# A change to a kernel

A Trainium2 kernel in Tile. Each change is traced through the code before it is run; then its result is given, and at the end why.

## The inputs

From the reference program:

~~~python
D_MODEL = 1024
BATCH = 1
SEQ = 2048
DEPTH = 1
GRID_W = 64
CTX_LEN = 256
D_MIX = D_MODEL
C_CONV = D_MIX // 2
CONV_K = 31
N_HEADS = 8
QK_NOPE = 64
QK_ROPE = 32
V_DIM = 64
Q_LORA = 384
KV_LORA = 256
D_FF = 2816
FFN_K = 3
Q_BLOCK = 128
ROPE_THETA = 10000.0
LN_EPS = 1e-5
ALPHA = (2 * DEPTH) ** 0.25
BETA = (8 * DEPTH) ** -0.25
D_IN = 2 * C_CONV + Q_LORA + KV_LORA + QK_ROPE
SOFTMAX_SCALE = (QK_NOPE + QK_ROPE) ** -0.5
kernel_name = 'hybrid_conformer_mla_convffn_prefix_ctx'
_drawn_inputs = setup_inputs
def setup_inputs(seed: int = 0) -> dict:
    key = jax.random.key(seed)
    ks = jax.random.split(key, 32)
    L = DEPTH
    def nrm(k, shape, s):
        return s * jax.random.normal(k, shape, jnp.float32)
    return {
        'x': nrm(ks[0], (BATCH, SEQ, D_MODEL), 1.0),
        'c': nrm(ks[1], (BATCH, D_MODEL), 1.0),
        'ctx': nrm(ks[2], (BATCH, CTX_LEN, D_MODEL), 1.0),
        'c_ctx': nrm(ks[3], (D_MODEL,), 1.0),
        'w_ada': nrm(ks[4], (L, D_MODEL, 6 * D_MODEL), D_MODEL ** -0.5),
        'b_ada': nrm(ks[5], (L, 6 * D_MODEL), 0.02),
        'w_in': nrm(ks[6], (L, D_MODEL, D_IN), D_MODEL ** -0.5),
        'conv_dw_w': nrm(ks[7], (L, CONV_K, C_CONV), CONV_K ** -0.5),
        'conv_dw_b': nrm(ks[8], (L, C_CONV), 0.02),
        'conv_ln_g': 1.0 + nrm(ks[9], (L, C_CONV), 0.05),
        'conv_ln_b': nrm(ks[10], (L, C_CONV), 0.02),
        'q_norm_g': 1.0 + nrm(ks[11], (L, Q_LORA), 0.05),
        'w_uq': nrm(ks[12], (L, Q_LORA, N_HEADS * (QK_NOPE + QK_ROPE)), Q_LORA ** -0.5),
        'kv_norm_g': 1.0 + nrm(ks[13], (L, KV_LORA), 0.05),
        'w_ukv': nrm(ks[14], (L, KV_LORA, N_HEADS * (QK_NOPE + V_DIM)), KV_LORA ** -0.5),
        'w_o': nrm(ks[15], (L, D_MIX, D_MODEL), BETA * D_MIX ** -0.5),
        'b_o': nrm(ks[16], (L, D_MODEL), 0.02),
        'ln1_g': 1.0 + nrm(ks[17], (L, D_MODEL), 0.05),
        'ln1_b': nrm(ks[18], (L, D_MODEL), 0.02),
        'w_up': nrm(ks[19], (L, D_MODEL, 2 * D_FF), D_MODEL ** -0.5),
        'ffn_dw_w': nrm(ks[20], (L, FFN_K, 2 * D_FF), FFN_K ** -0.5),
        'ffn_dw_b': nrm(ks[21], (L, 2 * D_FF), 0.02),
        'w_down': nrm(ks[22], (L, D_FF, D_MODEL), BETA * D_FF ** -0.5),
        'b_down': nrm(ks[23], (L, D_MODEL), 0.02),
        'ln2_g': 1.0 + nrm(ks[24], (L, D_MODEL), 0.05),
        'ln2_b': nrm(ks[25], (L, D_MODEL), 0.02),
    }
def setup_inputs(seed=0):
    import zlib
    import numpy as np
    out = dict(_drawn_inputs(seed))
    spreads = {}
    factors = {'ctx': 8.0,
     'c_ctx': 3.424,
     'b_ada': 3.515,
     'conv_dw_b': 8.0,
     'conv_ln_g': 7.313,
     'conv_ln_b': 37.085,
     'q_norm_g': 8.0,
     'w_uq': 3.331,
     'kv_norm_g': 8.0,
     'b_o': 5.384,
     'ln1_b': 2.825,
     'ffn_dw_b': 7.625,
     'b_down': 5.432,
     'ln2_b': 2.812}
    for name, (base, spread) in spreads.items():
        noise = np.random.default_rng([zlib.crc32(name.encode()), seed]).standard_normal(out[name].shape)
        drawn = base * np.exp(spread * noise) if base else spread * noise
        out[name] = __import__('jax').numpy.asarray(drawn.astype(out[name].dtype))
    for name, factor in factors.items():
        out[name] = (out[name] * factor).astype(out[name].dtype)
    return out
~~~

## The kernel

This version passes the check below. Parts that the changes do not touch are left out, as marked.

~~~python
import math
from contextlib import ExitStack
import numpy as np
import concourse.bass as bass
import concourse.tile as tile
from concourse import mybir
from concourse.masks import make_identity
from concourse._compat import with_exitstack
F32 = mybir.dt.float32
F32R = mybir.dt.float32r
F16 = mybir.dt.float16
AF = mybir.ActivationFunctionType
ALU = mybir.AluOpType
AX = mybir.AxisListType
PSUM = bass.MemoryType.PSUM
DRAM = bass.MemoryType.DRAM
P = 128
D = 1024
KB = D // P
SEQ = 2048
NT = SEQ // P
CTX = 256
NKEY = CTX + SEQ
NKB = NKEY // P
CONVC = 512
CK = 31
HALO = CK // 2
NH = 8
QL = 384
KVL = 256
FF = 2816
NF = FF // P
EPS = 1e-5
ALPHA = 2.0 ** 0.25
SCALE = 96.0 ** -0.5
SHIFT = 14.0 * math.log(2.0)
HT = SEQ // 2
HW = HT + 2
US = HW // 3
PC = 256
PC3 = 320
DRS = ((4, 4, 3, 3), (2, 2, 1, 2), (0, 0, 0, 0))
DRQ = (5, 17)
DR = (0, 0, 0, 0, 1, 1, 1)
SUB = 384
HP = 400
# ... lines 47 to 54 stand in the diff
def layer(ctx, tc, t, out):
    nc = tc.nc
    V, S, G, T = nc.vector, nc.scalar, nc.gpsimd, nc.tensor
    dma = nc.sync.dma_start
    gdma = nc.gpsimd.dma_start
    def pool(es, name, bufs=1, space=None, side=None):
        kw = {"space": space} if space is not None else {}
        if side is not None:
            kw["side"] = side
        if space is None or space == PSUM:
            kw["reuse_waits"] = "tile"
        return es.enter_context(tc.tile_pool(name=name, bufs=bufs, **kw))
    def sub_lo(eng, lo, full, hi):
        eng.tensor_tensor(lo, full, hi.bitcast(F32), op=ALU.subtract)
    def mm3(ps, lh, ll, rh, rl, first, last):
        T.matmul(ps, lhsT=lh, rhs=rh, start=first, stop=False)
        T.matmul(ps, lhsT=lh, rhs=rl, start=False, stop=False)
        T.matmul(ps, lhsT=ll, rhs=rh, start=False, stop=last)
    const = pool(ctx, "const")
    dram = pool(ctx, "dram", space=DRAM)
    ident = const.tile([P, P], F32, name="ident")
    make_identity(nc, ident)
    mhalf = const.tile([P, 8], F32, name="mhalf")
    G.memset(mhalf, -0.5)
    ones = const.tile([P, P], F32, name="ones")
    G.memset(ones, 1.0)
# ... lines 81 to 95 left out
    d_q = dram.tile([NH, P, SEQ], F32, name="d_q")
    d_k = dram.tile([4, P, NKEY], F32, name="d_k")
    d_conv = dram.tile([4, P, SEQ], F32, name="d_conv")
    d_h2 = dram.tile([KB, P, SEQ], F32, name="d_h2")
    d_r2 = dram.tile([SEQ, D], F32, name="d_r2")
    d_attn = dram.tile([SEQ, NH, 64], F32, name="d_attn")
    d_vv = dram.tile([NH, P, NKB, 130], F16, name="d_vv")
    d_vec = dram.tile([2, P, D], F32, name="d_vec")
    d_v = dram.tile([4, P, SEQ], F32, name="d_v")
    d_act = dram.tile([NF, P, SEQ], F32, name="d_act")
    d_res = dram.tile([SEQ, 512], F32, name="d_res")
    def rstd_of(pl, var_ap, n=1):
        r = pl.tile([P, n], F32, tag="rstd", name="rstd", bufs=6)
        V.tensor_scalar(r, var_ap, EPS, None, op0=ALU.add)
        G.tensor_tensor(r, r, mhalf[:, 0:n], op=ALU.pow)
        return r
    def bn(pl, src, nchunk, mv):
        st = pl.tile([P, nchunk, 6], F32, tag="bnst", name="bnst", bufs=4)
        w = 512
        for i in range(nchunk):
            V.bn_stats(st[:, i, :], src[:, i * w:(i + 1) * w])
        V.bn_aggr(mv, st)
    e1 = ExitStack()
    ps1 = pool(e1, "ps1", space=PSUM)
    def ptile(name):
        return ps1.tile([P, 512], F32, tag="a", name=name, bufs=8)
    s2 = const.tile([P, KB, 2], F32, name="s2")
    S.activation(s2, c_col, AF.Silu)
    rst = const.tile([P, NT + 2], F32, name="rst")
    conv_es = ExitStack()
    cvp = pool(conv_es, "cvp", side="left")
    e2 = ExitStack()
    p1 = pool(e2, "p1", side="right")
    ew = ExitStack()
    pw = pool(ew, "pw", side="left")
# ... lines 131 to 135 left out
    def x_load(n):
        src = t["ctx"][(n - NT) * P:(n - NT + 1) * P, :] if n >= NT else t["x"][n * P:(n + 1) * P, :]
        xts[n] = p1.tile([P, D], F32, tag="xt", name="xt", bufs=3)
        dma(xts[n], src)
    def x_stats(n):
        bn(p1, xts[n], 2, mvx[:, n, :])
        V.tensor_scalar(rst[:, n:n + 1], mvx[:, n, 1:2], EPS, None, op0=ALU.add)
        G.tensor_tensor(rst[:, n:n + 1], rst[:, n:n + 1], mhalf[:, 0:1], op=ALU.pow)
    def x_norm(n):
        V.tensor_scalar(xts[n], xts[n], mvx[:, n, 0:1], rst[:, n:n + 1], op0=ALU.subtract, op1=ALU.mult)
    tx = {}
    def t_x(n):
        tx[n] = [ptile("xtr"), ptile("xtr")]
        for k in range(KB):
            T.transpose(tx[n][k // 4][:, (k % 4) * P:(k % 4 + 1) * P], xts[n][:, k * P:(k + 1) * P], ident)
    man1 = ExitStack()
# ... lines 152 to 157 left out
    def mod_rows(c0, ps):
        pt = ptile("padt")
        mrow = p1.tile([2, 512], F32, tag="f", name="mrow", bufs=1)
        S.copy(mrow, ps[0:2, :])
        yield
        for i in range(4):
            T.transpose(pt[:, 2 * i:2 * i + 2], mrow[:, i * P:(i + 1) * P], ident[0:2, 0:2])
        b0 = c0 // P
        V.tensor_tensor(mod[:, b0:b0 + 4, :], pt[:, 0:8].rearrange("p (n two) -> p n two", two=2),
                        bada_col[:, b0:b0 + 4].unsqueeze(2).to_broadcast([P, 4, 2]), op=ALU.add)
        yield
    mr = None
    dacc = [cvp.tile([P, 512], F32, tag="cy", name="dacc", bufs=4) for _ in range(2)]
    for c0 in (0, 512, 1024):
        ps = ptile("pada")
        for k in range(KB):
            w = t2k("wada")
            dma(w, t["w_ada"][k * P:(k + 1) * P, c0:c0 + 512])
            T.matmul(ps[0:2, :], lhsT=s2[:, k, :], rhs=w, start=(k == 0), stop=(k == KB - 1))
            if mr is not None and k == 1:
                next(mr)
                mr = None
            if k % 3 == 2:
                kd = c0 // 512 * 2 + k // 3
                if kd < KB:
                    w = cvp.tile([P, 512], F32, tag="ctm", name="wadad", bufs=2)
                    dma(w, t["w_ada"][kd * P:(kd + 1) * P, 1536:2048])
                    for m in range(2):
                        if kd == 0:
                            V.tensor_scalar(dacc[m], w, s2[:, kd, m:m + 1], None, op0=ALU.mult)
                        else:
                            V.scalar_tensor_tensor(dacc[m], w, s2[:, kd, m:m + 1], dacc[m], op0=ALU.mult, op1=ALU.add)
        mr = mod_rows(c0, ps)
        next(mr)
# ... lines 192 to 196 left out
    for kd in range(6, KB):
        w = cvp.tile([P, 512], F32, tag="ctm", name="wadad", bufs=2)
        dma(w, t["w_ada"][kd * P:(kd + 1) * P, 1536:2048])
        for m in range(2):
            V.scalar_tensor_tensor(dacc[m], w, s2[:, kd, m:m + 1], dacc[m], op0=ALU.mult, op1=ALU.add)
    t_x(order[1])
    pt = ptile("padt")
    for i in range(4):
        for m in range(2):
            T.matmul(pt[:, 2 * i + m:2 * i + m + 1], lhsT=dacc[m][:, i * P:(i + 1) * P], rhs=ones[:, 0:1], start=True, stop=True)
# ... lines 207 to 212 left out
    def w_in_ld():
        for nm, c0, w, pl, alt in WIN:
            for hk in range(2):
                rows = slice(hk * 512, (hk + 1) * 512)
# ... lines 217 to 236 left out
    bg = []
    def drip(n):
        for _ in range(n):
            while bg:
                r = next(bg[0], None)
                if r is None:
                    bg.pop(0)
                    continue
                break
    def flush():
        while bg:
            drip(1)
# ... lines 249 to 254 left out
    def ada_bg():
        nxt = ada_ld(0)
        yield 1
        fin = None
        for q in range(8):
            acc = cvp.tile([P, 512], F32, tag="cy", name="macc", bufs=4)
            for hk in range(2):
                w = nxt
                if 2 * q + hk + 1 < 16:
                    nxt = ada_ld(2 * q + hk + 1)
# ... lines 265 to 274 left out
        for _ in range(2):
# ... lines 276 to 304 left out
        for _ in range(4):
# ... lines 306 to 309 left out
        for _ in range(4):
# ... lines 311 to 330 left out
    def conv_bg(groups, cvp, ptile, pc):
        vn = None
        for g in groups:
            need = min(4 * g + 4, NT - 1)
# ... lines 335 to 359 left out
            for tk in range(8):
# ... lines 361 to 379 left out
                if 0 <= i < 4:
# ... lines 381 to 383 left out
                    tok = g * 512 + i * P
# ... lines 385 to 387 left out
    def evac_x(n):
        m = 1 if n >= NT else 0
        f = p1.tile([P, KB, P], F32, tag="f", name="f", bufs=1)
        for k in range(KB):
            S.activation(f[:, k, :], tx[n][k // 4][:, (k % 4) * P:(k % 4 + 1) * P], AF.Identity,
                         scale=mod[:, 8 + k, m:m + 1], bias=mod[:, k, m:m + 1])
# ... lines 394 to 401 left out
    def mm_tok(name, n, w):
        ps = ptile(name)
        wh, wl = win[name]
# ... lines 405 to 467 left out
    for _ in range(4):
# ... lines 469 to 486 left out
    fw = const.tile([P, 44, 3], F32, name="fw")
    dma(fw, t["ffn_w"])
    fb = col("ffn_b", 44)
    for q in range(NTT + 1):
        n = order[q] if q < NTT else -1
        pv_ = order[q - 1] if q >= 1 else -1
# ... lines 493 to 553 left out
            wqr = [p3w.tile([P, 1024], F32, tag="wq", name="wq", bufs=3) for _ in range(3)]
# ... lines 555 to 655 left out
    for _ in range(5):
# ... lines 657 to 735 left out
    NCH, CW = 6, 1152
    ep = ExitStack()
    pso = pool(ep, "pso", space=PSUM)
    pss = pool(ep, "pss", space=PSUM)
    ewp = ExitStack()
# ... lines 741 to 746 left out
    def scores(u):
# ... lines 748 to 753 left out
        for a in range(NCH):
            ps = pss.tile([P, 512], F32, tag="s", name="s", bufs=7)
# ... lines 756 to 762 left out
    def exps(sl, mx):
        ph = at.tile([P, 2, NKEY], F16, tag="ph", name="ph", bufs=PB[1])
        p32s = []
        for hf in range(2):
            p32 = at.tile([P, CW], F32, tag="p32", name="p32", bufs=PB[0])
            for a in range(3):
                S.activation(p32[:, a * SUB:(a + 1) * SUB], sl[hf * 3 + a][:, :SUB], AF.Exp, scale=SCALE,
                             bias=mx[:, NCH + 1:NCH + 2])
# ... lines 771 to 791 left out
        for kb in range(NKB):
# ... lines 793 to 816 left out
    g1b = wpa.tile([P, D], F32, name="g1b")
# ... lines 818 to 833 left out
    def conv_split(cf, ch, cl, eng):
        S.copy(ch, cf)
        sub_lo(eng, cl, cf, ch)
    ys = {}
    def y_conv(tt, ch, cl):
        ys[tt] = [pss.tile([P, 512], F32, tag="s", name="y", bufs=7) for _ in range(2)]
        for c in range(2):
            sl = slice(c * 512, (c + 1) * 512)
            for k in range(4):
                mm3(ys[tt][c], ch[:, k, :], cl[:, k, :], woh[k][:, sl], wol[k][:, sl], k == 0, False)
    def y_attn(tt, ah, al):
        for c in range(2):
            sl = slice(c * 512, (c + 1) * 512)
            for k in range(4):
                mm3(ys[tt][c], ah[:, k, :], al[:, k, :], woh[4 + k][:, sl], wol[4 + k][:, sl], False, k == 3)
# ... lines 849 to 851 left out
    st, ex, pts = {}, {}, {}
# ... lines 853 to 856 left out
    for u in range(NU + LAG + 1):
        h, qt = divmod(u, NT)
        if u < NU:
            if h + 1 < NH and 1 <= qt <= KC:
                kl.append(k_load(h + 1, qt - 1, d_k))
            if h == 0 and KC + 1 <= qt <= 2 * KC:
                kl.append(k_load(1, qt - KC - 1, None))
            if qt % 4 == 0 and u + 4 < NU:
                ql_ = q_load(*divmod(u // 4 + 1, 4))
# ... lines 866 to 868 left out
            if u == WU - 2:
                dma(g1b, d_vec[0])
            if WU <= u < WU + 32 and u % 4 == 0:
                wo_ld((u - WU) // 8, (u - WU) // 4 % 2, wpa, 1)
            if u in (NU - 6, NU - 4):
                tt = (u - NU + 6) // 2
                early[tt] = atk.tile([P, 4, P], F32, tag="qst", name="cf", bufs=1)
                dma(early[tt], d_conv[:, :, tt * P:(tt + 1) * P].rearrange("j p n -> p j n"))
            if u >= NU - 12 and u % 3 == 0 and len(wraw) < 4:
# ... lines 878 to 880 left out
                wraw[k] = rw[:, (k % 2) * D:(k % 2 + 1) * D]
                dma(wraw[k], t["w_o"][k * P:(k + 1) * P, :])
            st = scores(u)
        if u - 1 in ex:
            pts[u - 1] = splits(*ex.pop(u - 1))
        w = u - LAG
        if u == NU:
            e4.close()
            e5 = ExitStack()
            wpb = pool(e5, "wpb", side="left")
        if u in (NU, NU + 2):
            y_conv((u - NU) // 2, *early[(u - NU) // 2])
        if w in pts:
            po = values(w, pts.pop(w))
        if w >= 1 and w % 4 == 0:
            combine(w - 1)
        if u < NU:
            ph, p32s = exps(*st)
# ... lines 899 to 902 left out
            if qt >= 2 and kl:
                k_split(*kl.pop(0))
            if qt % 4 == 1 and u + 4 < NU:
                qs_[u // 4 + 1] = q_split(ql_)
            if WU <= u < WU + 32 and u % 4 == 2:
                wo_split((u - WU) // 8, (u - WU) // 4 % 2, wpa, G)
            if u in (NU - 5, NU - 3):
# ... lines 910 to 912 left out
                conv_split(early[tt], e_hl[:, 0, tt], e_hl[:, 1, tt], G)
                early[tt] = (e_hl[:, 0, tt], e_hl[:, 1, tt])
        elif w < NU:
            evac(w, po)
            wo_split(4 + u - NU, 0, wpb, V)
            wo_split(4 + u - NU, 1, wpb, G)
    e4k.close()
    ec3 = ExitStack()
    c3p = pool(ec3, "c3p", side="right")
    xr, cfs, ats, ach, chs, nrm = {}, {}, {}, {}, {}, {}
    def w5_ldx(tt):
        xr[tt] = wpb.tile([P, D], F32, tag="x", name="x", bufs=3)
        dma(xr[tt], t["x"][tt * P:(tt + 1) * P, :])
    def w5_ld(tt):
        ats[tt] = wpb.tile([P, 384], F32, tag="at_", name="at_", bufs=2)
        dma(ats[tt], d_attn[tt * P:(tt + 1) * P, 0:6, :].rearrange("p h d -> p (h d)"))
    def w5_ldc(tt):
        cfs[tt] = wpb.tile([P, 4, P], F32, tag="cf", name="cf", bufs=2)
        dma(cfs[tt], d_conv[:, :, tt * P:(tt + 1) * P].rearrange("j p n -> p j n"))
    def w5_x(tt):
        S.activation(xr[tt], xr[tt], AF.Identity, scale=stats_m[:, tt, 0:1], bias=stats_m[:, tt, 1:2])
        G.tensor_tensor(xr[tt], xr[tt], g1b, op=ALU.add)
    def w5_conv(tt):
        h = wpb.tile([P, 4, P], F32R, tag="ch", name="ch", bufs=2)
        l = wpb.tile([P, 4, P], F32R, tag="cl", name="cl", bufs=2)
        conv_split(cfs.pop(tt), h, l, G)
        chs[tt] = (h, l)
    def w5_atr(tt):
        p = pso.tile([P, 512], F32, tag="o", name="otr", bufs=1)
        for j in range(4):
            T.transpose(p[:, j * P:(j + 1) * P], ats[tt][:, j * P:(j + 1) * P] if j < 3 else oh7[:, tt, :], ident)
        return p
    def w5_at(tt, p):
        h = wpb.tile([P, 4, P], F32R, tag="ah", name="ah", bufs=2)
        l = wpb.tile([P, 4, P], F32R, tag="al", name="al", bufs=2)
        pv = p.rearrange("p (j n) -> p j n", j=4)
        S.copy(h, pv)
        V.tensor_tensor(l, pv, h.bitcast(F32), op=ALU.subtract)
        ach[tt] = (h, l)
    def w5_res(tt):
        x = xr[tt]
        st_ = wpb.tile([P, 2, 6], F32, tag="bnst", name="bnst", bufs=2)
        mv = wpb.tile([P, 2], F32, tag="mv", name="mv", bufs=2)
        for c in range(2):
            sl = slice(c * 512, (c + 1) * 512)
            V.tensor_tensor(x[:, sl], ys[tt][c], x[:, sl], op=ALU.add)
            V.bn_stats(st_[:, c, :], x[:, sl])
        V.bn_aggr(mv, st_)
        ys.pop(tt)
        r = rstd_of(wpb, mv[:, 1:2])
        nb = wpb.tile([P, 1], F32, tag="nb", name="nb", bufs=2)
        V.scalar_tensor_tensor(nb, mv[:, 0:1], -1.0, r, op0=ALU.mult, op1=ALU.mult)
        nrm[tt] = (r, nb)
    def w5_norm(tt):
        x = xr[tt]
        r, nb = nrm.pop(tt)
        S.activation(x, x, AF.Identity, scale=r, bias=nb)
        dma(d_r2[tt * P:(tt + 1) * P, :], x)
    def w5_htr(tt):
        ps = []
        for hf in range(2):
            p = pss.tile([P, 512], F32, tag="s", name="htr", bufs=7)
            for j in range(4):
                k = hf * 4 + j
                T.transpose(p[:, j * P:(j + 1) * P], xr[tt][:, k * P:(k + 1) * P], ident)
            ps.append(p)
        return ps
    def w5_h2(tt, ps):
        h2 = wpb.tile([P, KB, P], F32, tag="h2", name="h2", bufs=1)
        for k in range(KB):
# ... lines 983 to 988 stand in the diff
    for c in range(2):
        dma(bos[c], t["b_o"][c * 512:(c + 1) * 512].partition_broadcast(P))
    w5_ldx(0)
    w5_ld(1)
    for c in range(2):
        G.tensor_tensor(g1b[:, c * 512:(c + 1) * 512], g1b[:, c * 512:(c + 1) * 512], bos[c], op=ALU.mult)
    w5_at(0, w5_atr(0))
    w5_x(0)
    nc_ = 2
    for tt in range(NT + 1):
# ... lines 999 to 1004 stand in the diff
        if tt + 1 < NT:
            w5_ldx(tt + 1)
        if tt + 2 < NT:
            w5_ld(tt + 2)
        if 2 <= tt < NT:
            y_conv(tt, *chs.pop(tt))
        if tt >= 1:
            w5_res(tt - 1)
        if 2 <= tt + 1 < NT:
            w5_conv(tt + 1)
        if tt >= 1:
            w5_norm(tt - 1)
        if tt + 1 < NT:
            w5_x(tt + 1)
        drip(W5D[0])
        if tt + 1 < NT:
            ap_ = w5_atr(tt + 1)
        if tt < NT:
            y_attn(tt, *ach.pop(tt))
        drip(W5D[1])
        if tt + 1 < NT:
            w5_at(tt + 1, ap_)
        if tt >= 1:
            hp_ = w5_htr(tt - 1)
        if tt >= 1:
            w5_h2(tt - 1, hp_)
        drip(W5D[2])
# ... lines 1032 to 1178 stand in the diff
            if j == 0:
                S.copy(v2(e1t), pv_(ps))
            else:
                V.tensor_tensor(v2(adds[j][0]), pv_(ps), v2(adds[j][1]), op=ALU.add)
            if j == 4:
# ... lines 1184 to 1200 stand in the diff
                yt["b"] = fx.tile([P, HT], F32, tag="yb", name="yb", bufs=1)
                conv3(half, NF + f, cb, yt["b"])
            def f1():
                yt["a"] = fx.tile([P, HT], F32, tag="ya", name="ya", bufs=2)
                conv3(half, f, ca, yt["a"])
            def f2():
                S.activation(yt["a"], yt["a"], AF.Silu)
            def f3():
                V.tensor_tensor(yt["a"], yt["a"], yt["b"], op=ALU.mult)
                dma(d_act[f, :, half * HT:(half + 1) * HT], yt["a"])
            return [f0, f1, f2, f3]
        tail = fin()
    for fn in tail:
# ... lines 1214 to 1281 stand in the diff
        S.activation(acc, acc, AF.Identity, scale=r, bias=nb)
# ... lines 1283 to 1292 stand in the diff
    def acc_mk(tt):
        acc, res = accs[tt]
# ... lines 1295 to 1344 stand in the diff
def _tables():
    tok = np.arange(SEQ)
    inv = np.power(np.float32(10000.0), -np.arange(8, dtype=np.float32) / np.float32(8.0)).astype(np.float32)
    row = (tok // 64).astype(np.float32)
    colm = (tok % 64).astype(np.float32)
    ang = np.concatenate([row[:, None] * inv, colm[:, None] * inv], axis=-1)
    cs, sn = np.cos(ang), np.sin(ang)
    rot = np.stack([cs, sn], axis=1).reshape(NT, P, 2, 16).transpose(1, 0, 2, 3)
    one = np.ones((64, SEQ), np.float32)
    rope = np.concatenate([cs.T, cs.T, sn.T, sn.T], axis=0)
    qtab = np.stack([np.concatenate([one, rope]), np.concatenate([rope, one])])
    return np.ascontiguousarray(rot, dtype=np.float32), np.ascontiguousarray(qtab, dtype=np.float32)
def arrays_of(inputs):
    f = {k: np.asarray(v) for k, v in inputs.items()}
    a = {}
    a["x"] = f["x"].reshape(SEQ, D)
    a["ctx"] = f["ctx"].reshape(CTX, D)
    a["c_cols"] = np.stack([f["c"].reshape(KB, P), f["c_ctx"].reshape(KB, P)], axis=-1).transpose(1, 0, 2)
    a["w_ada"] = f["w_ada"][0]
    a["b_ada"] = _cols(f["b_ada"], 48)
    a["b_ada_row"] = f["b_ada"].reshape(6 * D)
# ... lines 1366 to 1381 left out
    a["b_o"] = f["b_o"].reshape(D)
    a["ln1_g"] = _cols(f["ln1_g"], KB)
    a["ln1_b"] = _cols(f["ln1_b"], KB)
    a["ln1_g_row"] = f["ln1_g"].reshape(D)
    a["ln1_b_row"] = f["ln1_b"].reshape(D)
    a["w_up"] = f["w_up"][0].reshape(KB, P, 2 * NF, P).transpose(2, 1, 0, 3)
    a["ffn_w"] = f["ffn_dw_w"][0].reshape(3, 2 * NF, P).transpose(2, 1, 0)
    a["ffn_b"] = _cols(f["ffn_dw_b"], 2 * NF)
    a["w_down"] = f["w_down"][0]
    a["b_down"] = f["b_down"].reshape(D)
    a["ln2_g"] = f["ln2_g"].reshape(D)
    a["ln2_b"] = f["ln2_b"].reshape(D)
    a["rot"], a["qtab"] = _tables()
    return {k: np.ascontiguousarray(v) for k, v in a.items()}
def kernel(**inputs):
# ... lines 1397 to 1402 left out
    out = nc.dram_tensor("out_0", (SEQ, D), F32, kind="ExternalOutput").ap()
# ... lines 1404 to 1406 left out
    return np.asarray(r.results[0]["out_0"]).reshape(1, SEQ, D)
~~~

## The check

Each version is built for the chip and then run in the instruction-level simulator with its race detector on. The run must end, and the outputs must be finite and agree with the reference within bounds. A version can fail by a data race, a semaphore race, a deadlock, NaN or inf, wrong values, a read of memory that it has not written, or a refusal by the build. The simulator fills memory that was never written with NaN and refuses most reads of bytes that still belong to an earlier tile. Tile gives a tile its slot at its first write; tiles of one tag take their slots in the order in which the code first writes them, while other ready work may be reordered; a deadlock over slots is found when the kernel is built.

## Change 1, to the kernel above

~~~diff
--- before.py
+++ after.py
@@ -47,8 +47,9 @@
 PB = (4, 4, 3)
 KN = (640, 832, 4)
 LFB = 4
-WQB = 11
+WQB = 9
 RNG = 6
+FRB = 6
 W5C = 11
 W5D = (2, 2, 0)
 @with_exitstack
@@ -983,6 +984,131 @@
             S.activation(h2[:, k, :], ps[k // 4][:, (k % 4) * P:(k % 4 + 1) * P], AF.Identity, scale=G_c[:, k:k + 1], bias=B_c[:, k:k + 1])
         dma(d_h2[:, :, tt * P:(tt + 1) * P].rearrange("k p n -> p k n"), h2)
         xr.pop(tt)
+    HC = 516
+    HB = HC // 2
+    NPR = 7
+    OPS = ("b11", "t2", "b21", "t3", "t1", "t4", "b22")
+    hop = {}
+    def f_tile(nm):
+        return fr.tile([P, HC], F32, tag="f", name=nm, bufs=FRB)
+    def h_tile(i, nm):
+        pl = fr if i < 2 else fh
+        return (pl.tile([P, 4, HC], F32R, tag=f"hh{i}", name=nm + "h", bufs=1),
+                pl.tile([P, 4, HC], F32R, tag=f"hl{i}", name=nm + "l", bufs=1))
+    NEED = {"b11": ((0, 0),), "t2": ((0, 0), (0, 1), (1, 1)), "b21": ((1, 0),), "t3": ((0, 1), (1, 1)),
+            "t1": ((0, 0), (0, 1)), "t4": ((0, 0), (0, 1), (1, 0), (1, 1)), "b22": ((1, 1),)}
+    def fill(half, which):
+        need = [q for q in ((0, 1), (1, 1), (0, 0), (1, 0)) if any(q in NEED[o] for o in which)]
+        def load(kk):
+            b = {}
+            for kb, nb in need:
+                f = f_tile("fb")
+                r0 = nb * HC + (-1 if half == 0 else SEQ + 1 - 2 * HC)
+                r1 = r0 + HC
+                a0, a1 = max(r0, 0), min(r1, SEQ)
+                if a0 > r0:
+                    G.memset(f[:, 0:a0 - r0], 0.0)
+                if a1 < r1:
+                    G.memset(f[:, HC - (r1 - a1):], 0.0)
+                dma(f[:, a0 - r0:a1 - r0], d_h2[kb * 4 + kk, :, a0:a1])
+                b[kb, nb] = f
+            return b
+        b = load(0)
+        yield
+        for o in which:
+            hop[half, o] = h_tile(OPS.index(o), "o")
+        def put(o, src, eng):
+            hh, hl = hop[half, o]
+            S.copy(hh[:, kk, :], src)
+            sub_lo(eng, hl[:, kk, :], src, hh[:, kk, :])
+        for kk in range(4):
+            if "b11" in which:
+                put("b11", b[0, 0], G)
+            if "b21" in which:
+                put("b21", b[1, 0], G)
+            if "b22" in which:
+                put("b22", b[1, 1], G)
+            if "t3" in which:
+                t3 = f_tile("t3")
+                V.tensor_tensor(t3, b[1, 1], b[0, 1], op=ALU.subtract)
+            if "t2" in which or "t1" in which:
+                V.tensor_tensor(b[0, 1], b[0, 1], b[0, 0], op=ALU.subtract)
+                V.tensor_tensor(b[1, 1], b[1, 1], b[0, 1], op=ALU.subtract)
+            if "t4" in which:
+                V.tensor_tensor(b[1, 0], b[1, 0], b[1, 1], op=ALU.subtract)
+            if "t1" in which:
+                put("t1", b[0, 1], V)
+                put("t4", b[1, 0], V)
+            if "t2" in which:
+                put("t2", b[1, 1], V)
+            if "t3" in which:
+                put("t3", t3, V)
+            if kk < 3:
+                b = load(kk + 1)
+            yield
+    raws, wsp = {}, {}
+    WOP = ("a11", "s2", "a12", "s3", "s1", "a22", "s4")
+    def w_tile(nm):
+        return fr.tile([P, 4, P], F32, tag="wq", name=nm, bufs=WQB)
+    def w_ld(f):
+        r = {}
+        for nm, blk, kb in (("a11", f, 0), ("a21", NF + f, 0), ("a22", NF + f, 1), ("a12", f, 1)):
+            r[nm] = w_tile(nm)
+            dma(r[nm], t["w_up"][blk, :, kb * 4:kb * 4 + 4, :])
+        return r
+    def w_sum(r, j):
+        if j == 0:
+            r["s1"] = w_tile("s1")
+            V.tensor_tensor(r["s1"], r["a21"], r["a22"], op=ALU.add)
+        elif j == 1:
+            r["s2"] = w_tile("s2")
+            V.tensor_tensor(r["s2"], r["s1"], r["a11"], op=ALU.subtract)
+        elif j == 2:
+            r["s3"] = w_tile("s3")
+            V.tensor_tensor(r["s3"], r["a11"], r["a21"], op=ALU.subtract)
+        elif j == 3:
+            r["s4"] = w_tile("s4")
+            V.tensor_tensor(r["s4"], r["a12"], r["s2"], op=ALU.subtract)
+    def w_split(r, j):
+        w = r[WOP[j]]
+        h = fr.tile([P, 4, P], F32R, tag="wuh", name="wuh", bufs=RNG)
+        l = fr.tile([P, 4, P], F32R, tag="wul", name="wul", bufs=RNG)
+        S.copy(h, w)
+        sub_lo(G, l, w, h)
+        return h, l
+    def prod(j, half, wp_, ps):
+        wh, wl = wp_
+        hh, hl = hop[half, OPS[j]]
+        for k in range(4):
+            for n, (lw, rx) in enumerate(((wh, hh), (wh, hl), (wl, hh))):
+                for s_ in range(2):
+                    T.matmul(ps[:, s_, :HB], lhsT=lw[:, k, :], rhs=rx[:, k, s_ * HB:(s_ + 1) * HB],
+                             start=(k == 0 and n == 0), stop=(k == 3 and n == 2))
+    def cps(nm):
+        return ps6.tile([P, 2, 512], F32, tag="c", name=nm, bufs=4)
+    def pv_(ps):
+        return ps[:, :, :HB]
+    def v2(ap):
+        return ap.rearrange("p (s n) -> p s n", s=2)
+    def eu(nm):
+        return fx.tile([P, HC], F32, tag=nm, name=nm, bufs=1)
+    def conv3(half, blk, c, y):
+        o = 1 if half == 0 else HT - (SEQ + 1 - 2 * HC)
+        S.activation(y, c[:, o:o + HT], AF.Identity, scale=fw[:, blk, 1:2], bias=fb[:, blk:blk + 1])
+        a = 1 if half == 0 else 0
+        V.scalar_tensor_tensor(y[:, a:], c[:, o - 1 + a:o - 1 + HT], fw[:, blk, 0:1], y[:, a:], op0=ALU.mult, op1=ALU.add)
+        z = HT - 1 if half == 1 else HT
+        V.scalar_tensor_tensor(y[:, :z], c[:, o + 1:o + 1 + z], fw[:, blk, 2:3], y[:, :z], op0=ALU.mult, op1=ALU.add)
+    def first_prep():
+        for _ in fill(0, ("b11", "t2")):
+            yield 1
+        raws[0] = w_ld(0)
+        yield 1
+        for j in range(4):
+            w_sum(raws[0], j)
+        for j in range(RNG):
+            wsp[0, j] = w_split(raws[0], j)
+            yield 1
     bg.append(conv_bg((3,), c3p, lambda nm: pss.tile([P, 512], F32, tag="s", name=nm, bufs=7), PC3))
     w5_ld(0)
     bos = [wpb.tile([P, 512], F32, tag="cf", name="bo", bufs=2) for _ in range(2)]
@@ -999,6 +1125,10 @@
         if tt == W5C:
             flush()
             ec3.close()
+            e6 = ExitStack()
+            fr = pool(e6, "fr", side="right")
+        if tt == W5C + 1:
+            bg.append(first_prep())
         while nc_ < NT and nc_ <= tt + 2 and (nc_ < 12 or tt >= W5C):
             w5_ldc(nc_)
             nc_ += 1
@@ -1032,147 +1162,74 @@
     e5.close()
     ewp.close()
     ep.close()
-    e6 = ExitStack()
-    fu = pool(e6, "fu", side="right")
+    flush()
+    e9 = ExitStack()
+    fh = pool(e9, "fh", side="left")
+    ps6 = pool(e9, "ps6", space=PSUM)
     e7 = ExitStack()
-    fx = pool(e7, "fx", side="right")
-    ps6 = pool(e7, "ps6", space=PSUM)
-    HC = 516
-    HB = HC // 2
-    NPR = 7
-    OPS = ("b11", "t2", "b21", "t3", "t1", "t4", "b22")
-    hop = {}
-    def f_tile(nm):
-        return fx.tile([P, HC], F32, tag="f", name=nm, bufs=8)
-    def fill(half, which):
-        for o in which:
-            i = OPS.index(o)
-            hop[half, o] = (fu.tile([P, 4, HC], F32R, tag=f"hh{i}", name="hh", bufs=1),
-                            fu.tile([P, 4, HC], F32R, tag=f"hl{i}", name="hl", bufs=1))
-        for kk in range(4):
-            b = {}
-            for kb in range(2):
-                for nb in range(2):
-                    f = f_tile(f"b{kb}{nb}")
-                    r0 = nb * HC + (-1 if half == 0 else SEQ + 1 - 2 * HC)
-                    r1 = r0 + HC
-                    a0, a1 = max(r0, 0), min(r1, SEQ)
-                    if a0 > r0:
-                        G.memset(f[:, 0:a0 - r0], 0.0)
-                    if a1 < r1:
-                        G.memset(f[:, HC - (r1 - a1):], 0.0)
-                    dma(f[:, a0 - r0:a1 - r0], d_h2[kb * 4 + kk, :, a0:a1])
-                    b[kb, nb] = f
-                yield
-            src = {"b11": b[0, 0], "b21": b[1, 0], "b22": b[1, 1]}
-            def put(o, eng):
-                hh, hl = hop[half, o]
-                S.copy(hh[:, kk, :], src[o])
-                sub_lo(eng, hl[:, kk, :], src[o], hh[:, kk, :])
-            if "b11" in which:
-                put("b11", V)
-                put("b21", G)
-            else:
-                put("b22", G)
-            yield
-            if "t3" in which:
-                src["t3"] = f_tile("t3")
-                G.tensor_tensor(src["t3"], b[1, 1], b[0, 1], op=ALU.subtract)
-            V.tensor_tensor(b[0, 1], b[0, 1], b[0, 0], op=ALU.subtract)
-            src["t1"] = b[0, 1]
-            V.tensor_tensor(b[1, 1], b[1, 1], b[0, 1], op=ALU.subtract)
-            src["t2"] = b[1, 1]
-            yield
-            if "t2" in which:
-                put("t2", V)
-                put("t3", V)
-            else:
-                put("t1", V)
-                V.tensor_tensor(b[1, 0], b[1, 0], b[1, 1], op=ALU.subtract)
-                src["t4"] = b[1, 0]
-                put("t4", V)
-            yield
-    raws, wsp = {}, {}
-    WOP = ("a11", "s2", "a12", "s3", "s1", "a22", "s4")
-    def w_tile(nm):
-        return fu.tile([P, 4, P], F32, tag="wq", name=nm, bufs=WQB)
-    def w_ld(f):
-        r = {}
-        for nm, blk, kb in (("a11", f, 0), ("a21", NF + f, 0), ("a22", NF + f, 1), ("a12", f, 1)):
-            r[nm] = w_tile(nm)
-            dma(r[nm], t["w_up"][blk, :, kb * 4:kb * 4 + 4, :])
-        return r
-    def w_sum(r, j):
-        if j == 0:
-            r["s1"] = w_tile("s1")
-            V.tensor_tensor(r["s1"], r["a21"], r["a22"], op=ALU.add)
-        elif j == 1:
-            r["s2"] = w_tile("s2")
-            V.tensor_tensor(r["s2"], r["s1"], r["a11"], op=ALU.subtract)
-        elif j == 2:
-            r["s3"] = w_tile("s3")
-            V.tensor_tensor(r["s3"], r["a11"], r["a21"], op=ALU.subtract)
-        elif j == 3:
-            r["s4"] = w_tile("s4")
-            V.tensor_tensor(r["s4"], r["a12"], r["s2"], op=ALU.subtract)
-    def w_split(r, j):
-        w = r[WOP[j]]
-        h = fx.tile([P, 4, P], F32R, tag="wuh", name="wuh", bufs=RNG)
-        l = fx.tile([P, 4, P], F32R, tag="wul", name="wul", bufs=RNG)
-        S.copy(h, w)
-        sub_lo(G, l, w, h)
-        return h, l
-    def prod(j, half, wp_, ps):
-        wh, wl = wp_
-        hh, hl = hop[half, OPS[j]]
-        for k in range(4):
-            for n, (lw, rx) in enumerate(((wh, hh), (wh, hl), (wl, hh))):
-                for s_ in range(2):
-                    T.matmul(ps[:, s_, :HB], lhsT=lw[:, k, :], rhs=rx[:, k, s_ * HB:(s_ + 1) * HB],
-                             start=(k == 0 and n == 0), stop=(k == 3 and n == 2))
-    def cps(nm):
-        return ps6.tile([P, 2, 512], F32, tag="c", name=nm, bufs=4)
-    def pv_(ps):
-        return ps[:, :, :HB]
-    def v2(ap):
-        return ap.rearrange("p (s n) -> p s n", s=2)
-    def eu(nm):
-        return fx.tile([P, HC], F32, tag=nm, name=nm, bufs=1)
-    def conv3(half, blk, c, y):
-        o = 1 if half == 0 else HT - (SEQ + 1 - 2 * HC)
-        S.activation(y, c[:, o:o + HT], AF.Identity, scale=fw[:, blk, 1:2], bias=fb[:, blk:blk + 1])
-        a = 1 if half == 0 else 0
-        V.scalar_tensor_tensor(y[:, a:], c[:, o - 1 + a:o - 1 + HT], fw[:, blk, 0:1], y[:, a:], op0=ALU.mult, op1=ALU.add)
-        z = HT - 1 if half == 1 else HT
-        V.scalar_tensor_tensor(y[:, :z], c[:, o + 1:o + 1 + z], fw[:, blk, 2:3], y[:, :z], op0=ALU.mult, op1=ALU.add)
+    fx = pool(e7, "fx", side="left")
     prs = [(half, f) for half in range(2) for f in range(NF)]
-    bgf = []
+    fills = []
     def fstep(n=1):
         for _ in range(n):
-            while bgf:
-                if next(bgf[0], 1) is None:
+            while fills:
+                if next(fills[0], 1) is None:
                     break
-                bgf.pop(0)
-    for _ in fill(0, OPS[:4]):
-        pass
-    raws[0] = w_ld(0)
-    for j in range(4):
-        w_sum(raws[0], j)
-    for j in range(RNG):
-        wsp[0, j] = w_split(raws[0], j)
-    for _ in fill(0, OPS[4:]):
-        pass
+                fills.pop(0)
+    fills.append(fill(0, ("b21", "t3")))
+    fills.append(fill(0, ("t1", "t4", "b22")))
+    NGR = 6
+    NUD = 2 * NT
+    gran = {}
+    def g_ld(i):
+        u, g = divmod(i, NGR)
+        nb = min(4, NF - g * 4)
+        a = w_tile("act")
+        tok = (u % NT) * P
+        dma(a[:, 0:nb, :], d_act[g * 4:g * 4 + nb, :, tok:tok + P].rearrange("f p n -> p f n"))
+        gran[i] = a
+    def g_split(i):
+        nb = min(4, NF - (i % NGR) * 4)
+        a = gran.pop(i)
+        h = fr.tile([P, 4, P], F32R, tag="wuh", name="ah", bufs=RNG)
+        l = fr.tile([P, 4, P], F32R, tag="wul", name="al", bufs=RNG)
+        S.copy(h[:, 0:nb, :], a[:, 0:nb, :])
+        sub_lo(V if i % 3 else G, l[:, 0:nb, :], a[:, 0:nb, :], h[:, 0:nb, :])
+        gran[i] = (h, l)
+    wdt, wdr = {}, {}
+    def wd_ld(dh, g):
+        wdr[dh, g] = []
+        for f in range(g * 4, min(g * 4 + 4, NF)):
+            w = f_tile("wd")[:, 0:512]
+            dma(w, t["w_down"][f * P:(f + 1) * P, dh * 512:(dh + 1) * 512])
+            wdr[dh, g].append(w)
+    def wd_prep(dh, g):
+        hh, hl = h_tile((dh * 6 + g) % 7, "wd")
+        for kk, w in enumerate(wdr.pop((dh, g))):
+            S.copy(hh[:, kk, :512], w)
+            sub_lo(G if kk % 2 else V, hl[:, kk, :512], w, hh[:, kk, :512])
+        wdt[dh, g] = (hh, hl)
+    LU = len(prs) * NPR
+    fstep(5)
     tail = []
     for p, (half, f) in enumerate(prs):
-        nxt = p + 1 < len(prs)
-        if nxt:
+        last = p + 1 == len(prs)
+        if not last:
             raws[p + 1] = w_ld(prs[p + 1][1])
+        else:
+            wd_ld(0, 0)
+            for i in range(3):
+                g_ld(i)
         ca = fx.tile([P, 2 * HC], F32, tag="ca", name="ca", bufs=1)
         cb = fx.tile([P, 2 * HC], F32, tag="cb", name="cb", bufs=1)
         e1t, u2, u3, u4 = eu("e1"), eu("u2"), eu("u3"), eu("u4")
         adds = ((None, None), (u2, e1t), (ca[:, 0:HC], e1t), (u3, u2), (cb[:, HC:], u3), (cb[:, 0:HC], u3), (ca[:, HC:], u4))
         todo_ = tail
         tail = []
+        if f == NF - 1 and half == 0:
+            fills.append(fill(1, OPS[:4]))
+            fills.append(fill(1, OPS[4:]))
+            fstep()
         for j in range(NPR):
             ps = cps("prod")
             prod(j, half, wsp.pop((p, j)), ps)
@@ -1184,17 +1241,22 @@
                 V.tensor_tensor(v2(u4), pv_(ps), v2(u2), op=ALU.add)
             if todo_:
                 todo_.pop(0)()
-            if nxt and j < 4:
+            if not last and j < 4:
                 w_sum(raws[p + 1], j)
-            pj = divmod(p * NPR + j + RNG, NPR)
-            if pj[0] in raws:
-                wsp[pj] = w_split(raws[pj[0]], pj[1])
-            fstep()
+            i = p * NPR + j + RNG
+            if i < LU:
+                wsp[divmod(i, NPR)] = w_split(raws[i // NPR], i % NPR)
+            else:
+                g_split(i - LU)
+            if last and j < 6:
+                wd_prep(0, j)
+                if j < 5:
+                    wd_ld(0, j + 1)
+            if last:
+                g_ld(j + 3)
+            if fills and (p == 0 or half == 1 or j >= 3):
+                fstep(2 if p == NF and j < 2 else 1)
         raws.pop(p)
-        if f == NF - 1 and half == 0:
-            bgf.append(fill(1, OPS[:4]))
-            bgf.append(fill(1, OPS[4:]))
-            fstep(100)
         def fin(half=half, f=f, ca=ca, cb=cb):
             yt = {}
             def f0():
@@ -1214,68 +1276,42 @@
         fn()
     e7.close()
     e8 = ExitStack()
-    fd = pool(e8, "fd", side="right")
-    ps7 = pool(e8, "ps7", space=PSUM)
+    fd = pool(e8, "fd", side="left")
     rows = {}
-    for nm in ("ag", "ab", "l2g", "l2b"):
+    for nm in ("g2", "ag", "ab", "l2g", "l2b"):
         rows[nm] = fd.tile([P, D], F32, name=nm)
-    g2r = fd.tile([P, D], F32, tag="acc", name="g2r", bufs=3)
-    bdr = fd.tile([P, D], F32, tag="acc", name="bdr", bufs=3)
-    dma(g2r, d_vec[1])
-    dma(bdr, t["b_down"].partition_broadcast(P))
-    dma(rows["ag"], t["ln1_g_row"].partition_broadcast(P))
-    dma(rows["ab"], t["ln1_b_row"].partition_broadcast(P))
-    dma(rows["l2g"], t["ln2_g"].partition_broadcast(P))
-    dma(rows["l2b"], t["ln2_b"].partition_broadcast(P))
-    G.tensor_tensor(bdr, bdr, g2r, op=ALU.mult)
-    V.tensor_scalar(rows["ag"], rows["ag"], ALPHA, None, op0=ALU.mult)
-    V.scalar_tensor_tensor(rows["ab"], rows["ab"], ALPHA, bdr, op0=ALU.mult, op1=ALU.add)
-    wdt = {}
-    g2h = {}
-    def wd_prep(dh):
-        c = slice(dh * 512, (dh + 1) * 512)
-        g2h[dh] = fd.tile([P, 512], F32, tag="g2h", name="g2h", bufs=1)
-        dma(g2h[dh], d_vec[1, :, c])
-        for g in range(6):
-            i = (dh * 6 + g) % 7
-            hh = fu.tile([P, 4, HC], F32R, tag=f"hh{i}", name="wdh", bufs=1)
-            hl = fu.tile([P, 4, HC], F32R, tag=f"hl{i}", name="wdl", bufs=1)
-            for kk in range(4):
-                f = g * 4 + kk
-                if f >= NF:
-                    break
-                w = w_tile("wd").rearrange("p a b -> p (a b)")
-                dma(w, t["w_down"][f * P:(f + 1) * P, c])
-                V.tensor_tensor(w, w, g2h[dh], op=ALU.mult)
-                S.copy(hh[:, kk, :512], w)
-                sub_lo(G if kk % 2 else V, hl[:, kk, :512], w, hh[:, kk, :512])
-                wdt[dh, f] = (hh[:, kk, :512], hl[:, kk, :512])
-                yield
-    NFH = NF // 2
-    acts, afs = {}, {}
-    def act_ld(u, c):
-        tt = u % NT
-        a = fd.tile([P, NFH, P], F32, tag="af", name="af", bufs=2)
-        dma(a, d_act[c * NFH:(c + 1) * NFH, :, tt * P:(tt + 1) * P].rearrange("f p n -> p f n"))
-        afs[u, c] = a
-    def act_split(u, c):
-        a = afs.pop((u, c))
-        h = fd.tile([P, NFH, P], F32R, tag="ah", name="ah", bufs=2)
-        l = fd.tile([P, NFH, P], F32R, tag="al", name="al", bufs=2)
-        S.copy(h, a)
-        sub_lo(V, l, a, h)
-        acts[u, c] = (h, l)
+    accs = {}
+    def acc_t():
+        return fd.tile([P, D], F32, tag="acc", name="acc", bufs=2)
+    def res_t():
+        return fd.tile([P, 512], F32, tag="res", name="res", bufs=2)
+    def d_rows():
+        dma(rows["g2"], d_vec[1])
+        yield
+        bdr = acc_t()
+        dma(bdr, t["b_down"].partition_broadcast(P))
+        dma(rows["ag"], t["ln1_g_row"].partition_broadcast(P))
+        dma(rows["ab"], t["ln1_b_row"].partition_broadcast(P))
+        dma(rows["l2g"], t["ln2_g"].partition_broadcast(P))
+        dma(rows["l2b"], t["ln2_b"].partition_broadcast(P))
+        yield
+        G.tensor_tensor(bdr, bdr, rows["g2"], op=ALU.mult)
+        V.tensor_scalar(rows["ag"], rows["ag"], ALPHA, None, op0=ALU.mult)
+        V.scalar_tensor_tensor(rows["ab"], rows["ab"], ALPHA, bdr, op0=ALU.mult, op1=ALU.add)
+        yield
     def d_fin(u, ps):
         dh, tt = divmod(u, NT)
         if dh == 0:
-            o = fd.tile([P, 512], F32, tag="res", name="res", bufs=2)
-            S.copy(o, ps)
+            o = res_t()
+            V.tensor_tensor(o, ps, rows["g2"][:, 0:512], op=ALU.mult)
             dma(d_res[tt * P:(tt + 1) * P, :], o)
             return
-        acc, res = accs.pop(tt)
-        V.tensor_tensor(acc[:, 512:], ps, acc[:, 512:], op=ALU.add)
+        acc, y, st = accs.pop(tt)
+        V.tensor_tensor(y, ps, rows["g2"][:, 512:], op=ALU.mult)
+        V.tensor_tensor(acc[:, 512:], acc[:, 512:], y, op=ALU.add)
+        V.bn_stats(st[:, 1, :], acc[:, 512:])
         mv = fd.tile([P, 2], F32, tag="mv", name="mv", bufs=2)
-        bn(fd, acc, 2, mv)
+        V.bn_aggr(mv, st)
         r = rstd_of(fd, mv[:, 1:2])
         nb = fd.tile([P, 1], F32, tag="nb", name="nb", bufs=2)
         V.scalar_tensor_tensor(nb, mv[:, 0:1], -1.0, r, op0=ALU.mult, op1=ALU.mult)
@@ -1283,10 +1319,8 @@
         V.tensor_tensor(acc, acc, rows["l2g"], op=ALU.mult)
         (V if tt == NT - 1 else G).tensor_tensor(acc, acc, rows["l2b"], op=ALU.add)
         dma(out[tt * P:(tt + 1) * P, :], acc)
-    accs = {}
     def acc_ld(tt):
-        acc = fd.tile([P, D], F32, tag="acc", name="acc", bufs=3)
-        res = fd.tile([P, 512], F32, tag="res", name="res", bufs=2)
+        acc, res = acc_t(), res_t()
         dma(acc, d_r2[tt * P:(tt + 1) * P, :])
         dma(res, d_res[tt * P:(tt + 1) * P, :])
         accs[tt] = (acc, res)
@@ -1295,50 +1329,49 @@
         G.tensor_tensor(acc, acc, rows["ag"], op=ALU.mult)
         G.tensor_tensor(acc, acc, rows["ab"], op=ALU.add)
         V.tensor_tensor(acc[:, 0:512], acc[:, 0:512], res, op=ALU.add)
-    NUD = 2 * NT
-    for c in range(2):
-        act_ld(0, c)
-    wp0 = wd_prep(0)
-    for _ in range(4):
-        next(wp0)
-    act_split(0, 0)
-    for _ in range(4):
-        next(wp0)
-    act_split(0, 1)
-    for _ in wp0:
-        pass
-    wp1 = None
+        st = fd.tile([P, 2, 6], F32, tag="bnst", name="bnst", bufs=2)
+        V.bn_stats(st[:, 0, :], acc[:, 0:512])
+        accs[tt] = (acc, res, st)
+    dr_ = d_rows()
+    next(dr_)
     pend = None
     for u in range(NUD):
         dh, tt = divmod(u, NT)
-        if u == NT - 1:
-            wp1 = wd_prep(1)
-            for _ in range(4):
-                next(wp1)
         if dh == 1:
             acc_ld(tt)
-        ps = ps7.tile([P, 512], F32, tag="d", name="d", bufs=8)
-        for c in range(2):
-            if u + 1 < NUD:
-                act_ld(u + 1, c)
-            ah, al = acts.pop((u, c))
-            for i in range(NFH):
-                f = c * NFH + i
-                mm3(ps, ah[:, i, :], al[:, i, :], *wdt[dh, f], f == 0, f == NF - 1)
-            if c == 0 and pend is not None:
+        ps = cps("down")[:, 0, :]
+        for g in range(NGR):
+            i = u * NGR + g
+            nb = min(4, NF - g * 4)
+            ah, al = gran.pop(i)
+            hh, hl = wdt[dh, g]
+            for kk in range(nb):
+                mm3(ps, ah[:, kk, :], al[:, kk, :], hh[:, kk, :512], hl[:, kk, :512], g == 0 and kk == 0, g == NGR - 1 and kk == nb - 1)
+            if i + RNG < NUD * NGR:
+                g_split(i + RNG)
+            if i + NPR + 3 < NUD * NGR:
+                g_ld(i + NPR + 3)
+            if g == 1 and pend is not None:
                 d_fin(*pend)
                 pend = None
-            if u + 1 < NUD:
-                act_split(u + 1, c)
-        if dh == 1:
-            acc_mk(tt)
+            if g == 2 and u < 3:
+                next(dr_, None)
+            if g == 3 and dh == 1:
+                acc_mk(tt)
+            if u == NT - 1:
+                if g == 0:
+                    wd_ld(1, 0)
+                    wd_prep(1, 0)
+                    wd_ld(1, 1)
+                elif g < 6:
+                    wd_prep(1, g)
+                    if g < 5:
+                        wd_ld(1, g + 1)
         pend = (u, ps)
-        if u == NT - 1:
-            for _ in wp1:
-                pass
     d_fin(*pend)
     man1.close()
     e8.close()
+    e9.close()
     e6.close()
 def _cols(a, n):
     return np.ascontiguousarray(np.reshape(a, (n, P)).T)
~~~

### Trace

**Step 1. The hunks in order.**
- Constants: `WQB` goes from 11 to 9, and `FRB = 6` is new.
- The FFN helpers move above the output-projection loop. Tags `f`, `wq`, `wuh`, `wul`, `hh0/hl0` and `hh1/hl1` go to pool `fr`, and `hh2..6` go to `fh`. `fill` becomes selective and prefetches. `first_prep` is new.
- At `tt == W5C` pool `fr` opens on the right. At `W5C + 1` `first_prep` joins `bg`.
- After the loop: `flush()`, then pools `fh`, `ps6` and `fx`; a list `fills`; granule helpers `g_ld`/`g_split`; `wd_ld`/`wd_prep`; `fstep(5)`.
- Pair loop: the last pair loads w_down and the activations; `fstep` runs under a new condition.
- - Down phase: `fd` goes left, gate 2 is applied after PSUM, PSUM comes from `cps("down")`, the statistics are split in two, and `e9.close()` is added.

**Step 2. Does `first_prep` read `d_h2` too early?** For half 0, `r0 = nb * HC - 1`, so the columns are -1..514 and 515..1030. Column -1 is cleared by `G.memset(f[:, 0:a0 - r0], 0.0)`. Column 1030 lies in token tile 8. Iteration `tt` writes tile `tt - 1`, so by the end of `tt = 11` tiles 0..10 have been written, and the first drip of `first_prep` comes at `tt = 12`. The data precedes the load.

**Step 3. Tag `f`, 6 slots.** `("b11", "t2")` needs (0,1), (1,1), (0,0): three tiles a load. `("t1", "t4", "b22")` needs four, and the next four are loaded only after the `put` calls on the first four. `OPS[:4]` adds a `t3` tile, five in all. Every tile that must free a slot has its readers issued before the next load, so no cycle forms here.

**Step 4. The values inside `fill`.** `put("b22", b[1, 1], G)` and the `t3` difference come before the in-place `b[1, 1] -= b[0, 1]`, and b21 comes before `b[1, 0] -= b[1, 1]`. These are the old formulas in the old order. Group `("b21", "t3")` skips the in-place branch and loads (0,1), (1,1), (1,0), which is all it reads.

**Step 5. Tag `wq`, 9 slots.** When pair p starts, only `s4` of pair p is unsplit, because splits run 6 ahead. Four loads make 5 live, and the sums bring it to 8 after `s4` is split at j = 0. In pair 43, three granules join that one `s4`, and later four granules at most are live. Nine suffices.

**Step 6. Does half 1 overwrite half 0's operands?** At p = 21 `fstep()` only loads. At j = 3, after `prod(3)`, kk = 0 goes to `hh0..hh3`, whose half-0 products 0..3 are already issued. j = 4, 5, 6 do kk = 1, 2, 3. At p = 22, j = 0 takes two steps: the first pops the spent generator and makes the load, the second does kk = 0. j = 1 does kk = 1 and 2, and j = 2 does kk = 3. `prod(4)` follows at j = 4. Half 1 is complete in time.

**Step 7. Is half 0 complete in time?** The queue is `fill(0, ("b21", "t3"))`, called A, then `fill(0, ("t1", "t4", "b22"))`, called B. Each yields once after `b = load(0)` and once per kk: five yields. `fstep(5)` therefore does A's load and kk = 0..3 and leaves A spent but still queued. So b21 and t3 are whole.

In pair 0, `fstep(2 if p == NF and j < 2 else 1)` gives 1, because p = 0 and NF = 22. The call stands at the end of the j body, after `prod(j, half, wsp.pop((p, j)), ps)`:
- end of j = 0: `next(A, 1)` returns 1, A is popped, and the `while` goes on to B's load, which yields None and breaks;
- end of j = 1: the `hop` tiles and B's kk = 0;
- end of j = 2: kk = 1;
- end of j = 3: kk = 2;
- j = 4: `prod(4)` comes first, and kk = 3 only afterwards.

`OPS[4]` is `t1`. `prod` runs `for k in range(4)` and reads `rx[:, k, ...]` from `hh` and `hl`, so k = 3 reads `[:, 3, :]` of both t1 tiles. Their only writers are `put("t1", b[0, 1], V)` at kk = 0, 1, 2 so far.

**Step 8. Could another line write that quarter first?** `first_prep` fills only b11 and t2, and `flush()` runs only `bg`. `fstep(5)` stops at A's fifth yield. The j body between `prod` and `fstep` holds the PSUM evacuation, `todo_` (empty in pair 0), `w_sum` and `w_split`; none touches `hop`. The `hh4` and `hl4` tiles are the first of their tags in the fresh pool `fh`, so nothing valid lies there. Tile derives its waits from accesses already recorded, so the matmul gets no wait on a write that is coded later; that write is ordered after the read instead. The read is therefore of bytes that this tile has never had written, on every schedule. t4 and b22 finish at the end of j = 4, ahead of products 5 and 6.

**Step 9. Remaining places, briefly.** `wd_prep(0, j)` reuses `hh{j}` after `prod(j)`, the last reader of `OPS[j]`. At u = 15, `wd_prep(1, g)` takes slot (6+g)%7, which is 6 and then g-1, whose w_down group has had its products issued. `ps6` is 4 tiles of 2 banks, 8 banks, opened after `ep.close()`; each matmul keeps to one 2 KiB bank, the limit the Trainium skill's PSUM page gives. Gate 2 after the sum equals gate 2 on the weights.

**Step 10. Space.** FFN phase before: 115584 + 22528 + 70080 = 208192 bytes. After: `fr` 12480 + 18432 + 24576 + 33024 = 88512, `fh` 82560, `fx` 28864, total 199936, so smaller. `fd` has about 32768 in place of `fx`: 203840 plus small tiles, still smaller. While `fr` overlaps `wpa` and `wpb` the total cannot be formed, because their left-out tiles are not printed. What `man1` enters is likewise not printed.

**Step 11. Forecast.** The one certain fault is in pair 0 at j = 4: the product with t1 takes its fourth k block before `fill` has written it. NaN in PSUM or wrong values would only be consequences; the read itself should be met first, as a read of unwritten or stale bytes in the new `fh` tile. A build refusal over the unseen space total stays possible but is not supported by printed lines.

Verdict before the run: it reads memory that it has not written, or goes out of bounds (chance of passing: 4 in 100).

### Result

The version read memory that it had not written, or went out of bounds.

~~~text
RuntimeError: Attempt to read data for sbuf tensor oh_20300 (id: 2077) accessed memory that's potentially conflicting with
  - woh3_15439 (line 827, id: 1555)
~~~

## Trying a fix

Step 7 found it: `oh_20300` (id 2077) is an `h_tile(..., "o")` high half, very likely t1's. Its unwritten kk = 3 quarter still counts as `woh3_15439` (line 827, id 1555). The repair can advance the second fill one step before pair 0: `fstep(5)` is short.

~~~diff
--- before.py
+++ after.py
@@ -1211,5 +1211,5 @@
         wdt[dh, g] = (hh, hl)
     LU = len(prs) * NPR
-    fstep(5)
+    fstep(6)
     tail = []
     for p, (half, f) in enumerate(prs):
~~~

The sixth step pops the spent generator and makes the second fill's first load; the ends of j = 0..3 then write kk = 0..3, all coded before `prod(4)`. The load takes four of six `f` slots, whose earlier readers are already issued, so no slot cycle or space is added. What remains is a second fault behind the first, in the down phase or in left-out lines, which the stopped run never reached. Chance of passing: 88 in 100.

The patched version passed the check.

The pass bears out the count for the second fill and settles the forecast's worry about a later fault; the patched version was not run on a chip. The patch cures the fault: all four t1 blocks are coded before `prod(4)`. Each step of the second fill now comes one step earlier in the code: its four first loads stand before pair 0 instead of after its first product. The name `oh` serves every operand, but the t1 tiles are the only ones that a product reads before their last block is coded, and the pass of the patched version fits that reading.

## Why change 1 failed

The rule is the check's: most reads of bytes that still belong to an earlier tile are refused; and Tile adds no wait on a write coded later than the read. Before the change `for _ in fill(0, OPS[4:])` ran to its end before the pairs, so every operand of half 0 was whole. On a chip (not run) the product would take in whatever bytes an earlier tile had left in that quarter; the message names `woh3_15439`, whose line 827 is left out.

The trace in hindsight. The forecast was right. Step 7 decided it, and Step 8 shut out other writers. The pass of the patched version, which differs only in the number of steps before pair 0, bears both out.

Step 5 is false in "the sums bring it to 8": `a11` and `a21` are last read at `j` = 2 by the sum `s3`, so seven are live at most, then six at the sum `s4`. Nine slots suffice still.

Step 10 rested on left-out pools for the overlap; the patched version built and passed, so the doubt about space is settled.

To carry over. When a filling generator is advanced inside the loop that consumes its result, count every yield, including the load step, up to the first product that reads each operand's last block.
